# A change to a kernel

A Trainium2 kernel in Tile for eight cores. Each change is traced through the code before it is run; then its result is given, and at the end why.

## The inputs

From the reference program:

~~~python
D_MODEL = 2048
BATCH = 1
SEQ = 256
DEPTH = 2
MIX_WIDTH = D_MODEL
RWKV_WIDTH = MIX_WIDTH // 2
RWKV_HEAD = 64
RWKV_HEADS = RWKV_WIDTH // RWKV_HEAD
DECAY_LORA = 64
ICLR_LORA = 64
VRES_LORA = 32
GATE_LORA = 128
ATTN_WIDTH = MIX_WIDTH - RWKV_WIDTH
ATTN_HEAD = 128
ATTN_HEADS = ATTN_WIDTH // ATTN_HEAD
MOBA_BLOCK = 256
MOBA_TOPK = 3
QUERY_CHUNK = 16
ROPE_THETA = 10000.0
D_FF = 4 * D_MODEL
NORM_EPS = 1e-6
LNX_EPS = 64e-5
N_SHIFT = 3 * RWKV_WIDTH + DECAY_LORA + ICLR_LORA + GATE_LORA
N_IN = N_SHIFT + 3 * ATTN_WIDTH
kernel_name = 'hybrid_rwkv7_moba_sandwich'
_drawn_inputs = setup_float32
def setup_float32(seed: int = 0) -> dict:
    key = jax.random.key(0)
    ks = iter(jax.random.split(key, 32))
    nrm = lambda shape, scale: jax.random.normal(next(ks), shape, jnp.float32) * scale
    gain = lambda shape: 1.0 + nrm(shape, 0.05)
    unif = lambda shape: jax.random.uniform(next(ks), shape, jnp.float32)
    L, Lv, C = DEPTH, DEPTH - 1, RWKV_WIDTH
    return {
        'x': nrm((BATCH, SEQ, D_MODEL), 1.0),
        'norm_mix_pre': gain((L, D_MODEL)),
        'norm_mix_post': gain((L, D_MODEL)),
        'norm_mlp_pre': gain((L, D_MODEL)),
        'norm_mlp_post': gain((L, D_MODEL)),
        'w_in': nrm((L, D_MODEL, N_IN), D_MODEL ** -0.5),
        'w_in_vres': nrm((Lv, D_MODEL, VRES_LORA), D_MODEL ** -0.5),
        'shift_mu': unif((L, N_SHIFT)),
        'shift_mu_vres': unif((Lv, VRES_LORA)),
        'decay_w0': nrm((L, C), 0.5),
        'decay_w2': nrm((L, DECAY_LORA, C), 0.5 * DECAY_LORA ** -0.5),
        'iclr_a0': nrm((L, C), 0.5),
        'iclr_a2': nrm((L, ICLR_LORA, C), 0.5 * ICLR_LORA ** -0.5),
        'vres_v0': nrm((Lv, C), 0.5),
        'vres_v2': nrm((Lv, VRES_LORA, C), 0.5 * VRES_LORA ** -0.5),
        'gate_g2': nrm((L, GATE_LORA, C), GATE_LORA ** -0.5),
        'k_k': 0.85 + nrm((L, C), 0.05),
        'k_a': gain((L, C)),
        'r_k': nrm((L, RWKV_HEADS, RWKV_HEAD), 0.1),
        'lnx_gain': gain((L, C)),
        'lnx_bias': nrm((L, C), 0.01),
        'w_out': nrm((L, MIX_WIDTH, D_MODEL), MIX_WIDTH ** -0.5),
        'w_up': nrm((L, D_MODEL, D_FF), D_MODEL ** -0.5),
        'w_down': nrm((L, D_FF, D_MODEL), D_FF ** -0.5),
    }
def setup_float32(seed=0):
    import zlib
    import numpy as np
    out = dict(_drawn_inputs(seed))
    spreads = {}
    factors = {'k_k': 4.206, 'lnx_bias': 5.364}
    for name, (base, spread) in spreads.items():
        noise = np.random.default_rng([zlib.crc32(name.encode()), seed]).standard_normal(out[name].shape)
        drawn = base * np.exp(spread * noise) if base else spread * noise
        out[name] = __import__('jax').numpy.asarray(drawn.astype(out[name].dtype))
    for name, factor in factors.items():
        out[name] = (out[name] * factor).astype(out[name].dtype)
    return out
def setup_inputs():
    return {k: jnp.asarray(v).astype(jnp.bfloat16) for k, v in setup_float32(0).items()}
~~~

## The kernel

This version passes the check below. Parts that the changes do not touch are left out, as marked.

~~~python
import math
import numpy as np
import ml_dtypes
import concourse.bass as bass
import concourse.tile as tile
from concourse import mybir
BF = mybir.dt.bfloat16
F32 = mybir.dt.float32
I32 = mybir.dt.int32
AF = mybir.ActivationFunctionType
ALU = mybir.AluOpType
PSUM = bass.MemoryType.PSUM
PE_NS = 66
GROUPS = [list(range(8))]
DEPTH = 2
LOGW = math.exp(-0.5) * 0.5
MESH = ("core_a", "core_b", "hbm")
RING = 18
PLANS = []
class Op:
    __slots__ = ("eng", "fn", "dur", "lat", "acc", "deps", "succ", "prio", "start", "end", "idx", "nd", "ready", "hold", "name")
    def __init__(self, eng, fn, dur, lat, acc):
        self.eng, self.fn, self.dur, self.lat, self.acc = eng, fn, dur, lat, acc
        self.deps, self.succ = {}, []
        self.hold = None
def _box(ap):
    size = mybir.dt.size(ap.dtype)
    pat = list(ap.ap)
    row = pat[0][0]
    off = ap.offset
    p0, f0 = (off // row, off % row) if row else (0, off)
    ext = sum((n - 1) * st for st, n in pat[1:]) + 1
    return ap.tensor.name, p0, p0 + pat[0][1], f0 * size, (f0 + ext) * size
class Planner:
    LAT = {"PE": 195, "DVE": 150, "ACT": 165, "POOL": 100, "DMA": 1900, "X": 1900}
    def __init__(self):
        self.ops = []
        self.prev = {}
        self.slots = {}
    def track(self, key, bufs, t):
        lst = self.slots.setdefault(key, [])
        if len(lst) >= bufs:
            self.prev[t.name] = lst[-bufs]
        lst.append(t.name)
    def add(self, eng, fn, dur, reads, writes):
        op = Op(eng, fn, dur, self.LAT[eng], [(_box(a), False) for a in reads] + [(_box(a), True) for a in writes])
        self.ops.append(op)
        return op
    def dep(self, op, on, lat):
        if on is not op:
            op.deps[on] = max(op.deps.get(on, 0), lat)
    def lat(self, a, b):
        if a.eng == b.eng == "PE":
            return 0
        if a.eng == b.eng:
            return {"DVE": 127, "ACT": 127}.get(a.eng, a.lat)
        return a.lat
    def link(self):
        hist = {}
        first = {}
        bank = {}
        for op in self.ops:
            for (nm, p0, p1, f0, f1), wr in op.acc:
                h = hist.setdefault(nm, [])
                if nm in self.prev:
                    first.setdefault(nm, []).append(op)
                for (q0, q1, g0, g1, o, w) in h:
                    if (wr or w) and q0 < p1 and p0 < q1 and g0 < f1 and f0 < g1:
                        raw = w and not (wr and o.eng == op.eng == "PE")
                        self.dep(op, o, self.lat(o, op) if raw or o.eng != op.eng else 0)
            for (nm, p0, p1, f0, f1), wr in op.acc:
                h = hist[nm]
                if wr:
                    h[:] = [e for e in h if not (p0 <= e[0] and e[1] <= p1 and f0 <= e[2] and e[3] <= f1)]
                h.append((p0, p1, f0, f1, op, wr))
            if op.eng == "PE":
                nm = next(x[0] for x, wr in op.acc if wr)
                if nm in bank:
                    self.dep(op, bank[nm], op.deps.get(bank[nm], 0))
                bank[nm] = op
        users = {}
        for op in self.ops:
            for (nm, *_), wr in op.acc:
                users.setdefault(nm, set()).add(op)
        for nm, ops in first.items():
            for o in users.get(self.prev[nm], ()):
                for op in ops:
                    self.dep(op, o, self.lat(o, op) if o.eng != op.eng else 0)
    def plan(self):
        self.link()
        for i, op in enumerate(self.ops):
            op.idx = i
            op.nd = len(op.deps)
            op.ready = 0.0
        for op in self.ops:
            for d in op.deps:
                d.succ.append(op)
        order, stack = [], [o for o in self.ops if o.nd == 0]
        while stack:
            o = stack.pop()
            order.append(o)
            for c in o.succ:
                c.nd -= 1
                if c.nd == 0:
                    stack.append(c)
        assert len(order) == len(self.ops), "cycle"
        for o in reversed(order):
            o.prio = o.dur + max([c.deps[o] + c.prio for c in o.succ], default=0)
        for o in self.ops:
            o.nd = len(o.deps)
# ... lines 111 to 113 left out
        def push(o):
            e = "DMA" if o.eng == "X" else o.eng
            cand.setdefault(e, []).append(o)
            free.setdefault(e, 0.0)
        for o in self.ops:
# ... lines 119 to 121 left out
        while True:
            best = None
            for e, lst in cand.items():
# ... lines 125 to 127 left out
                if not pool:
                    continue
                t = max(free[e], min(o.ready for o in pool))
                if best is None or t < best[0]:
                    best = (t, e, pool)
# ... lines 133 to 135 left out
            if e == "DMA":
                o = min(pool, key=lambda o: (o.ready, o.idx))
            else:
                o = max((o for o in pool if o.ready <= t), key=lambda o: (o.prio, -o.idx))
            cand[e].remove(o)
            o.start, o.end = t, t + o.dur
            free[e] = o.end
            if lock.get(e) is o:
                del lock[e]
            if o.hold is not None:
                lock[e] = o.hold
            done.append((o.start, seq, o))
            seq += 1
            for c in o.succ:
                c.nd -= 1
                c.ready = max(c.ready, o.end + c.deps[o])
                if c.nd == 0:
                    push(c)
        assert len(done) == len(self.ops), (len(done), len(self.ops))
        done.sort(key=lambda d: d[:2])
        return [o for _, _, o in done]
class Rec:
    def __init__(self, pl, eng, real):
        self._pl, self._eng, self._real = pl, eng, real
    def __getattr__(self, m):
        fn = getattr(self._real, m)
        def rec(*a, **k):
            aps = [x for x in list(a) + list(k.values()) if isinstance(x, bass.AP)]
            out = k["out"] if "out" in k else a[0]
            writes = [out] + ([k["accum_out"]] if "accum_out" in k else [])
            reads = [x for x in aps if not any(x is w for w in writes)]
            n = out.free_size()
            f4 = out.dtype == F32 or any(x.dtype == F32 for x in reads)
            if self._eng == "PE":
                dur = 66 * n / 128 * (4 if reads and reads[0].dtype == F32 and m == "matmul" else 1)
                if m == "matmul" and not k.get("start"):
                    reads = reads + [out]
            elif self._eng == "DVE":
                dur = 66 + 1.04 * n * (1 if f4 else 0.5)
                if m == "scalar_tensor_tensor":
                    dur = 130 + 1.04 * n
# ... lines 177 to 180 left out
                if m == "bn_stats":
                    dur = 131
            else:
                dur = (52 if m == "copy" else 94) + 0.83 * n
                if "accum_out" in k:
                    dur += 93
                if isinstance(k.get("scale"), bass.AP) or isinstance(k.get("bias"), bass.AP):
                    dur += 93
            self._pl.add(self._eng, lambda: fn(*a, **k).ins.name, dur, reads, writes)
        return rec
def input_shard_spec():
    return {
        "w_up": (None, None, MESH),
        "w_down": (None, MESH, None),
        "decay_w0": (None, MESH),
        "decay_w2": (None, None, MESH),
        "iclr_a0": (None, MESH),
        "iclr_a2": (None, None, MESH),
        "vres_v0": (None, MESH),
        "vres_v2": (None, None, MESH),
        "gate_g2": (None, None, MESH),
        "k_k": (None, MESH),
        "k_a": (None, MESH),
        "r_k": (None, MESH, None),
        "lnx_gain": (None, MESH),
        "lnx_bias": (None, MESH),
    }
def _const_arrays():
    bf = ml_dtypes.bfloat16
    s = np.arange(128)[:, None]
    t = np.arange(128)[None, :]
    strict = (s < t).astype(np.float32)
    incl = (s <= t).astype(np.float32)
    c = {}
    c["ident"] = np.eye(128, dtype=np.float32).astype(bf)
    c["identf"] = np.eye(128, dtype=np.float32)
    c["msc"] = np.concatenate([strict, incl, strict, incl], axis=1).astype(bf)
    lv = []
    for b in (1, 2, 4, 8, 16, 32, 64):
        m = (s // (2 * b) == t // (2 * b)) & (t % (2 * b) < b) & (s % (2 * b) >= b)
        lv.append(m.astype(np.float32) + np.eye(128, dtype=np.float32))
    c["mlv"] = np.concatenate(lv, axis=1).astype(bf)
    c["mca"] = np.where(s >= t, 0.0, -1e30).astype(np.float32)
    half = 64
    inv = (np.float32(10000.0) ** (-np.arange(half, dtype=np.float32) / np.float32(half))).astype(np.float32)
    ang = np.arange(256, dtype=np.float32)[:, None] * inv[None, :]
    cos = np.cos(ang).T.astype(np.float32)
    sin = np.sin(ang).T.astype(np.float32)
    c["cos"] = np.concatenate([cos, cos], axis=0)
    c["sin"] = np.concatenate([sin, -sin], axis=0)
    b8 = (s // 8 == t // 8).astype(np.float32)
    hd = (s // 64 == np.arange(2)[None, :]).astype(np.float32).astype(bf)
    groups = {
        "pf": (np.float32, [("b8", b8)]),
        "pb": (bf, [("ident", c["ident"])]),
        "qb": (bf, [("hd", hd), ("msc", c["msc"]), ("mlv", c["mlv"])]),
        "qf": (np.float32, [("identf", c["identf"]), ("cos", c["cos"]), ("sin", c["sin"]), ("mca", c["mca"])]),
    }
    c = {}
    for g, (dt, items) in groups.items():
        c[g] = (np.concatenate([v.astype(dt) for _, v in items], axis=1), [(k, v.shape[1]) for k, v in items])
    return c
def kernel(tc, ins, outs):
    nc = tc.nc
    pl = Planner()
    V, S, T = Rec(pl, "DVE", nc.vector), Rec(pl, "ACT", nc.scalar), Rec(pl, "PE", nc.tensor)
    Sync = mybir.DependencyInfo(mybir.DependencyClass.Sync, mybir.DependencyReason.DATA)
    out = outs[0]
    x_in = ins["x"][:, :, :].rearrange("b s d -> (b s) d")
    out2 = out[:, :, :].rearrange("b s d -> (b s) d")
    pid = nc.sync.partition_id()
    from contextlib import ExitStack
    with ExitStack() as es:
        cp = es.enter_context(tc.tile_pool(name="const", bufs=1))
        wp = es.enter_context(tc.tile_pool(name="ring", bufs=RING))
        gp = es.enter_context(tc.tile_pool(name="gath", bufs=1))
        sp = es.enter_context(tc.tile_pool(name="work", bufs=1))
        pp = es.enter_context(tc.tile_pool(name="psum", bufs=1, space=PSUM))
        cur = [0]
        def alloc(pool, shape, dt, tag, bufs, name):
            t = pool.tile(shape, dt, tag=tag, bufs=bufs, name=name)
            pl.track((id(pool), tag), bufs, t[:].tensor)
            return t
        def bank(hf, tag, dt=F32):
            return alloc(pp, [128, 512 if dt == F32 else 1024], dt, f"{tag}_{hf}", 2 if tag == "m" else 1, f"{tag}_{hf}")
        def wk(shape, dt, tag, bufs=None):
            if bufs is None:
                bufs = 2 if shape[-1] <= 8 else 1
            return alloc(sp, shape, dt, f"{tag}_{cur[0]}", bufs, tag)
        def ring(shape, name):
            return alloc(wp, shape, BF, "w", RING, name)
        def dma(eng, out, in_, after=None):
            box = {}
            def issue():
                d = eng.dma_start(out=out, in_=in_)
                box["ins"] = d.ins
                if after is not None:
                    tc.add_manual_dep(d.ins, after[1]["ins"].name, Sync, reason="bounded prefetch")
            n = out.nbytes() / 330 * (2 if in_.ap[-1][1] * 2 < 512 else 1)
            op = pl.add("DMA", issue, max(n, 10), [], [out])
            if after is not None:
                pl.dep(op, after[0], 1900)
            if dmas:
                pl.dep(op, dmas[-1], 0)
            dmas.append(op)
            return op, box
        dmas = []
        def exchange(hf, dsts, srcs, how, **kw):
            def issue():
                with tc.collective(replica_groups=GROUPS, shared_outs=[d[:] for d in dsts], sems=len(dsts), stream=f"s{hf}") as cc:
                    for i, (d, x) in enumerate(zip(dsts, srcs)):
                        inc = cc.remote_dma_broadcast_einops(d[:], x, remote_sem=cc.sems[i], **{how[0]: how[1]}, **kw)
                        cc.wait_inc(cc.sems[i], inc, acquire=[d[:]])
            trig = pl.add("POOL", issue, 100, srcs, [])
            xs = []
            for d, x in zip(dsts, srcs):
                o = pl.add("X", lambda: None, 730, [x], [d[:]])
                pl.dep(o, trig, 400)
                xs.append(o)
            wait = pl.add("POOL", lambda: None, 60, [], [])
            for o in xs:
                pl.dep(wait, o, 1500)
            trig.hold = wait
        ca = _const_arrays()
        cdram = {k: nc.inline_tensor(v[0], name="c_" + k) for k, v in ca.items()}
        C = {}
        def load_const(g, eng):
            arr, items = ca[g]
            t = cp.tile(list(arr.shape), F32 if arr.dtype == np.float32 else BF, name="k_" + g)
            dma(eng, t[:], cdram[g][:, :])
            o = 0
            for k, n in items:
                C[k] = t[:, o:o + n]
                o += n
        X = {}
        XS = {}
        gains = {}
        def load_gain(name, l, eng):
            g = cp.tile([128, 256], BF, name=f"g_{name}{l}")
            src = ins[name][l, :].rearrange("(q e) -> q e", q=8).unsqueeze(0).to_broadcast((16, 8, 256))
            dma(eng, g[:], src)
            gains[name, l] = g
        xb = [cp.tile([128, 256], BF, name=f"xb{hf}") for hf in range(2)]
        def load_x(hf):
            src = x_in[bass.ds(pid * 16 + hf * 128, 16), :].rearrange("t (q e) -> (t q) e", q=8)
            dma(nc.sync, xb[hf][:], src)
        load_x(0)
        load_gain("norm_mix_pre", 0, nc.scalar)
        load_const("pf", nc.scalar)
        load_const("pb", nc.scalar)
        load_x(1)
        chain = []
        def ring_dma(dst, src):
            chain.append(dma(nc.sync, dst, src, chain[-2] if len(chain) >= 2 else None))
        W = {}
        def load_lora(l):
            for i in range(2):
                t = ring([128, 8, 256], "wl")
                ring_dma(t[:], ins["w_in"][l, i * 1024:(i + 1) * 1024, 3072:3328].rearrange("(c p) n -> p c n", p=128))
                W[l, "lora", i] = t
            if l == 1:
                W[l, "vres"] = cp.tile([128, 16, 32], BF, name="wvres")
                ring_dma(W[l, "vres"][:], ins["w_in_vres"][0, :, :].rearrange("(c p) n -> p c n", p=128))
        def load_col(l, nm):
            off = dict(r=0, k=1024, v=2048, q=3328, ka=4352, va=5376)[nm]
            t = ring([128, 16, 128], "wi")
            ring_dma(t[:], ins["w_in"][l, :, bass.ds(pid * 128 + off, 128)].rearrange("(c p) n -> p c n", p=128))
            W[l, nm] = t
        def load_out(l):
            for i in range(2):
                t = ring([128, 2048], "wo")
                ring_dma(t[:], ins["w_out"][l, bass.ds(pid * 128 + i * 1024, 128), :])
                W[l, "out", i] = t
        def load_mlp(l):
            for i in range(8):
                t = ring([128, 2, 1024], "wu")
                ring_dma(t[:], ins["w_up"][l, i * 256:(i + 1) * 256, :].rearrange("(c p) n -> p c n", p=128))
                W[l, "up", i] = t
            for i in range(8):
                t = ring([128, 2048], "wd")
                ring_dma(t[:], ins["w_down"][l, i * 128:(i + 1) * 128, :])
                W[l, "dn", i] = t
        load_lora(0)
        load_col(0, "k")
        prow = cp.tile([22, 128], BF, name="prow")
        V.memset(prow[:], 0.0)
        D = nc.sync
# ... lines 368 to 376 left out
        lw2 = cp.tile([128, 2, 2, 128], BF, name="lw2")
# ... lines 378 to 383 left out
        g2 = cp.tile([128, 2, 128], BF, name="g2")
        dma(D, g2[:], ins["gate_g2"][:, :, :].rearrange("l k n -> k l n"))
        v2 = cp.tile([32, 128], BF, name="v2")
        dma(D, v2[:], ins["vres_v2"][0, :, :])
        lnx = cp.tile([128, 4, 128], BF, name="lnx")
        dma(D, lnx[:, 0:2, :], ins["lnx_gain"][:, :].unsqueeze(0).to_broadcast((128, 2, 128)))
        dma(D, lnx[:, 2:4, :], ins["lnx_bias"][:, :].unsqueeze(0).to_broadcast((128, 2, 128)))
        for nm in ("v", "q", "ka", "va"):
            load_col(0, nm)
        load_out(0)
        for k in ("norm_mix_post", "norm_mlp_pre", "norm_mlp_post"):
            load_gain(k, 0, D)
        load_mlp(0)
        load_gain("norm_mix_pre", 1, D)
        load_lora(1)
        for nm in ("k", "r", "v", "q", "ka", "va"):
            load_col(1, nm)
        for k in ("norm_mix_post", "norm_mlp_pre", "norm_mlp_post"):
            load_gain(k, 1, D)
        load_out(1)
        load_mlp(1)
        ident, identf = C["ident"], C["identf"]
        onesf = cp.tile([128, 128], F32, name="onesf")
        V.memset(onesf[:], 1.0)
        pv = cp.tile([128, 22], F32, name="pv")
        dv = cp.tile([128, 9], F32, name="dv")
        om = cp.tile([128, 22], F32, name="om")
        rkb = cp.tile([128, 2, 2], BF, name="rkb")
        def params():
            pt = bank(1, "m", BF)
            T.transpose(pt[:, 0:22], prow[:], ident[0:22, 0:22])
            V.tensor_copy(pv[:], pt[:, 0:22])
            V.tensor_scalar(dv[:, 0:4], pv[:, 10:14], 0.5, None, ALU.mult)
            V.tensor_scalar(dv[:, 4:6], pv[:, 16:18], 0.5, None, ALU.mult)
            V.tensor_scalar(dv[:, 6:8], pv[:, 16:18], -0.5, 1.0, ALU.mult, ALU.add)
            V.tensor_scalar(dv[:, 8:9], pv[:, 20:21], 0.5, None, ALU.mult)
            V.tensor_scalar(om[:], pv[:], -1.0, 1.0, ALU.mult, ALU.add)
            for l in range(2):
                V.tensor_scalar(rkb[:, l, :], C["hd"], pv[:, 18 + l:19 + l], None, ALU.mult)
        def rsqrt(dst, xh, n, tag, fill=()):
            fill = list(fill)
            def slot():
                if fill:
                    fill.pop(0)()
            yi = wk([128, n], I32, tag + "_yi")
            V.tensor_scalar(yi[:], xh.bitcast(I32), -0.5, float(0x5F3759DF - (1 << 22)), ALU.mult, ALU.add)
            slot()
            y = yi[:].bitcast(F32)
            for it in range(2):
                q = wk([128, n], F32, tag + f"_q{it}")
                for j in range(n):
                    V.scalar_tensor_tensor(q[:, j:j + 1], y[:, j:j + 1], xh[:, j:j + 1], y[:, j:j + 1], ALU.mult, ALU.mult)
                slot()
                yn = dst if it else wk([128, n], F32, tag + "_y")[:]
                V.scalar_tensor_tensor(yn, q[:], 1.5, y, ALU.subtract, ALU.mult)
                slot()
                y = yn
            while fill:
                slot()
        def send_h(hf, xg, rs2):
            h = [wk([128, 128], BF, f"h{i}") for i in range(2)]
            hs = [wk([128, 8, 16], BF, f"hs{i}{hf}") for i in range(2)]
            S.activation(h[0][:], xg[:, 0:128], AF.Copy, scale=rs2)
            V.tensor_scalar(h[1][:], xg[:, 128:256], rs2, None, ALU.mult)
            for i in range(2):
                ps = bank(hf, "z" + str(i), BF)
                T.transpose(ps[:, 0:128], h[i][:], ident[:])
                (V.tensor_copy if i else S.copy)(hs[i][:].rearrange("p q t -> p t q"), ps[:, 0:128].rearrange("p (t q) -> p t q", q=8))
            g = [alloc(gp, [128, 8, 128], BF, f"g{hf}{i}", 1, f"g{hf}{i}") for i in range(2)]
            exchange(hf, g, [x[:].rearrange("p q t -> p (q t)") for x in hs], ("repeat", "R p f -> S p R f"))
            return g
        CN = 0.5 / 2048.0
        def first_norm(hf):
            X[hf] = wk([128, 256], F32, f"x{hf}", 2)
            V.tensor_copy(X[hf][:], xb[hf][:])
            junk = wk([128, 256], BF, "junk")
            XS[hf] = wk([128, 1], F32, f"xs{hf}")
            S.activation(junk[:], X[hf][:], AF.Square, accum_out=XS[hf][:])
            xg = wk([128, 256], F32, "xg")
            V.tensor_tensor(xg[:], X[hf][:], gains["norm_mix_pre", 0][:], ALU.mult)
            ps = bank(hf, "m")
            T.matmul(ps[:, 0:1], lhsT=C["b8"], rhs=XS[hf][:], start=True, stop=True)
            xh = wk([128, 1], F32, "xh")
            V.tensor_scalar(xh[:], ps[:, 0:1], CN, 0.5e-6, ALU.mult, ALU.add)
            rs = wk([128, 1], F32, "rs")
            rsqrt(rs[:], xh[:], 1, "n")
            return send_h(hf, xg, rs[:])
        def reduce_norm(hf, ob, gpost, l, gnext, lnext):
            last = gnext is None
            rc = [alloc(gp, [128, 8, 128], BF, f"rc{hf}{i}", 1, f"rc{hf}{i}") for i in range(2)]
            exchange(hf, rc, [x[:] for x in ob], ("rearrange", "R (S t) (q e) -> S (t q) R e"), sizes=dict(t=16, q=8))
            yield 0, 1500
            G1 = gains[gpost, l]
            x = X[hf]
            og = wk([128, 256], F32, f"og{hf}")
            ps = bank(hf, "m")
            for i in range(2):
                cs = slice(128 * i, 128 * i + 128)
                t1 = wk([128, 4, 128], BF, "t1")
                V.tensor_tensor(t1[:], rc[i][:, 0:4, :], rc[i][:, 4:8, :], ALU.add)
                t2 = wk([128, 2, 128], BF, "t2")
                V.tensor_tensor(t2[:], t1[:, 0:2, :], t1[:, 2:4, :], ALU.add)
                o = wk([128, 128], F32, f"o{i}")
                V.tensor_tensor(o[:], t2[:, 0, :], t2[:, 1, :], ALU.add)
                sq = wk([128, 3], F32, f"sq{i}")
                junk = wk([128, 256], BF, "junk")
                S.activation(junk[:, 0:128], o[:], AF.Square, accum_out=sq[:, 0:1])
                V.tensor_tensor(og[:, cs], o[:], G1[:, cs], ALU.mult)
                if not last:
                    junk2 = wk([128, 256], BF, "junk2")
                    V.scalar_tensor_tensor(junk2[:, 0:128], x[:, cs], 2.0, og[:, cs], ALU.mult, ALU.mult, accum_out=sq[:, 1:2])
                    S.activation(junk[:, 128:256], og[:, cs], AF.Square, accum_out=sq[:, 2:3])
                nq = 1 if last else 3
                T.matmul(ps[:, 0:nq], lhsT=C["b8"], rhs=sq[:, 0:nq], start=i == 0, stop=i == 1)
                if i == 0:
                    yield 30, 900
            if not last:
                T.matmul(ps[:, 4:5], lhsT=C["b8"], rhs=XS[hf][:], start=True, stop=True)
            xh = wk([128, 1], F32, "xh")
            V.tensor_scalar(xh[:], ps[:, 0:1], CN, 0.5e-6, ALU.mult, ALU.add)
            rs = wk([128, 1], F32, "rs")
            if last:
                rsqrt(rs[:], xh[:], 1, "n")
                xn = wk([128, 256], BF, "xo")
                V.scalar_tensor_tensor(xn[:], og[:], rs[:], x[:], ALU.mult, ALU.add)
                xo = ring([128, 8, 256], f"xo{hf}")
                exchange(hf, [xo], [xn[:]], ("repeat", "R p f -> S p R f"))
                dst = out2[hf * 128:(hf + 1) * 128, :].rearrange("(R t) (q e) -> (t q) R e", R=8, q=8)
                pl.add("DMA", lambda: nc.sync.dma_start(out=dst, in_=xo[:]), 1600, [xo[:]], [])
                return
            s4 = wk([128, 2], F32, "s4")
            V.tensor_scalar(s4[:], ps[:, 1:3], CN, None, ALU.mult)
            s1 = wk([128, 1], F32, "s1")
            rsqrt(rs[:], xh[:], 1, "n",
                  fill=[lambda: V.tensor_scalar(s1[:], ps[:, 4:5], CN, 0.5e-6, ALU.mult, ALU.add)])
            aa = wk([128, 1], F32, "aa")
            V.scalar_tensor_tensor(aa[:], s4[:, 1:2], rs[:], s4[:, 0:1], ALU.mult, ALU.add)
            xn = wk([128, 256], F32, f"x{hf}", 2)
            V.scalar_tensor_tensor(xn[:], og[:], rs[:], x[:], ALU.mult, ALU.add)
            X[hf] = xn
            xh2 = wk([128, 1], F32, "xh2")
            V.scalar_tensor_tensor(xh2[:], aa[:], rs[:], s1[:], ALU.mult, ALU.add)
            xg = wk([128, 256], F32, "xg")
            rs2 = wk([128, 1], F32, "rs2")
            rsqrt(rs2[:], xh2[:], 1, "n",
                  fill=[lambda: V.tensor_tensor(xg[:], xn[:], gains[gnext, lnext][:], ALU.mult)])
            Gt[hf] = send_h(hf, xg, rs2[:])
            junk = wk([128, 256], BF, "junk")
            XS[hf] = wk([128, 1], F32, f"xs{hf}")
            S.activation(junk[:], xn[:], AF.Square, accum_out=XS[hf][:])
            yield 300, 6500
        def mm16(dst, wget, g, step=4):
            for c in range(16):
                T.matmul(dst, lhsT=wget(2 * (c % 8) + c // 8), rhs=g[c // 8][:, :, (c % 8) * 16:(c % 8) * 16 + 16], start=c == 0, stop=c == 15)
                if c % step == step - 1:
                    yield step * PE_NS, 0
        def cols(w, n):
            i, q0 = n // 2, 4 * (n % 2)
            return w[:].rearrange("p (q i e) -> p q i e", q=8, i=2)[:, q0:q0 + 4, i, :]
        VF = {}
        ST = {}
        ZM = {}
        KR = {}
        VT = {}
        Gt = {}
        def shift(l, hf, name, src, mc, dt, tag, rows=128):
            zm = wk([128, 129], F32, f"zm{hf}{name}")
            if hf == 0:
                V.memset(zm[0:rows, 0:1], 0.0)
            else:
                V.tensor_copy(zm[0:rows, 0:1], ZM[l, name][0:rows, 128:129])
            ZM[l, name] = zm
            S.activation(zm[0:rows, 1:129], src, AF.Copy, scale=pv[0:rows, mc:mc + 1])
            o = wk([128, 128], dt, tag)
            V.scalar_tensor_tensor(o[0:rows, :], src, om[0:rows, mc:mc + 1], zm[0:rows, 0:128], ALU.mult, ALU.add)
            return o
        def mix(l, hf):
            g = Gt[hf]
# ... lines 562 to 583 left out
            sq = wk([128, 128], BF, f"sqk{hf}")
            S.activation(sq[:], k[:], AF.Square, scale=pv[:, 14 + l:15 + l])
            ta = wk([128, 128], F32, f"ta{hf}")
            S.activation(ta[:], pu[:, 128:256], AF.Tanh, bias=dv[:, 2 + l:3 + l], scale=0.5)
# ... lines 588 to 605 left out
            xh = wk([128, 2], F32, "kxh")
            V.tensor_scalar(xh[:], pk[:, 0:2], 1e-24, 0.5, ALU.max, ALU.mult)
            rn = wk([128, 2], F32, "rn")
            m = wk([128, 128], F32, "m")
# ... lines 610 to 622 left out
            V.tensor_tensor(ar[:, 128:256], r[:], Pm[:, 1:129], ALU.mult)
            v = shift(l, hf, "v", brv[:, 128:256], 3 * l + 2, F32, f"v{hf}" if l else f"vf{hf}")
            yield from mm_attn_q(l, hf, g)
            prn = bank(hf, "m")
# ... lines 627 to 633 left out
            LT = []
            for h in range(2):
# ... lines 636 to 639 left out
                V.tensor_tensor(lt[:], pz[:, 0:128], C["msc"][:, 0:128], ALU.mult)
                LT.append(lt)
            sg = side(l, hf, locals())
            next(sg)
            yield 140, 400
            TU = []
            for h in range(2):
# ... lines 647 to 650 left out
                V.tensor_tensor(tu[:, 0:128], pz[:, 0:128], C["mlv"][:, 0:128], ALU.mult)
                TU.append(tu)
            next(sg)
            yield 200, 400
# ... lines 655 to 660 left out
            for b in range(1, 7):
                zz = []
                for h in range(2):
# ... lines 664 to 667 left out
                    V.tensor_tensor(z1[:], pz[:, 0:128], C["mlv"][:, b * 128:b * 128 + 128], ALU.mult)
                    zz.append(z1)
                next(sg, None)
                yield 270, 350
                for h in range(2):
# ... lines 673 to 675 left out
                    if b < 6:
                        T.matmul(pz[:, 0:128], lhsT=TU[h][:, 128:256], rhs=zz[h][:], start=True, stop=True)
                        S.copy(tn[:], pz[:, 0:256])
                    else:
                        S.copy(tn[:, 128:256], pz[:, 128:256])
                    TU[h] = tn
# ... lines 682 to 685 left out
            E = SIDE[l, hf]
# ... lines 687 to 709 left out
            def cent(h):
                c0, c1 = 64 * h, 64 * h + 64
                V.scalar_tensor_tensor(ee[:, c0:c1], py[:, c0:c1], mv[:, h, 0:1], E["lgg"][:, c0:c1], ALU.subtract, ALU.mult)
# ... lines 713 to 731 left out
            for n in range(4):
                a = bank(hf, ("m", "z0", "m", "z1")[n])
                T.matmul(a[:], lhsT=E["ya"][:], rhs=cols(W[l, "out", 1], n), start=True, stop=False)
                T.matmul(a[:], lhsT=yr[:], rhs=cols(W[l, "out", 0], n), start=False, stop=True)
                (S.copy if n % 2 else V.tensor_copy)(ob[n // 2][:, (n % 2) * 512:(n % 2) * 512 + 512], a[:])
                yield 525, 0
            yield from reduce_norm(hf, ob, "norm_mix_post", l, "norm_mlp_pre", l)
        AT = {}
        SIDE = {}
        def mm_attn_q(l, hf, g):
            AT[hf] = bank(hf, "m")
            yield from mm16(AT[hf][:, 0:128], lambda c: W[l, "q"][:, c, :], g)
        def mm_attn_kv(l, hf, g):
            yield from mm16(AT[hf][:, 128:256], lambda c: W[l, "ka"][:, c, :], g)
            yield from mm16(AT[hf][:, 256:384], lambda c: W[l, "va"][:, c, :], g)
            qk = wk([128, 256], F32, f"qk{hf}")
            S.copy(qk[:], AT[hf][:, 0:256])
            va = wk([128, 128], BF, f"va{hf}")
            S.copy(va[:], AT[hf][:, 256:384])
            AT[hf] = (qk, va)
        def side(l, hf, L):
# ... lines 753 to 755 left out
            E = {}
# ... lines 757 to 760 left out
            if l == 0:
                VF[hf] = v
            else:
                d = wk([128, 128], F32, "vdd")
                V.tensor_tensor(d[:], VF[hf][:], v[:], ALU.subtract)
# ... lines 766 to 772 left out
            SM = [None, None]
            E["SM"] = SM
            yield
            def scores(h):
                a, z = 64 * h, 64 * h + 64
                ps = bank(hf, "m")
                T.matmul(ps[:, 0:128], lhsT=bk[a:z, 0:128], rhs=ar[a:z, 128:256], start=True, stop=True)
                T.matmul(ps[:, 128:384], lhsT=bk[a:z, 128:256], rhs=ar[a:z, :], start=True, stop=True)
                sm = wk([128, 384], BF, f"sm{h}{hf}")
                V.tensor_tensor(sm[:], ps[:, 0:384], C["msc"][:, 128:512], ALU.mult)
                SM[h] = sm
# ... lines 784 to 809 left out
            S.activation(gt[:], gd[:], AF.Tanh, scale=0.5)
            yield
            qr = wk([128, 128], BF, f"qr{hf}")
            V.tensor_tensor(qr[:], rt[:, 0, :], rcs[:, 0, :], ALU.add)
            V.tensor_tensor(KR[l][:, t0:t0 + 128], rt[:, 1, :], rcs[:, 1, :], ALU.add)
            gsg = wk([128, 128], BF, f"gsg{hf}")
            V.tensor_scalar(gsg[:], gt[:], 0.5, 0.5, ALU.mult, ALU.add)
            yield
            n = 128 * (hf + 1)
            psc = bank(hf, "m")
            T.matmul(psc[:, 0:n], lhsT=qr[:], rhs=KR[l][:, 0:n], start=True, stop=True)
            sc = wk([128, 256], F32, f"sc{hf}")
            V.tensor_tensor(sc[:, t0:t0 + 128], psc[:, t0:t0 + 128], C["mca"], ALU.add)
            if hf:
                S.copy(sc[:, 0:128], psc[:, 0:128])
            yield
            nm = wk([128, 1], F32, "nm")
            V.reduce_max(nm[:], sc[:, 0:n], axis=mybir.AxisListType.X)
            scale = 128 ** -0.5
            nb = wk([128, 1], F32, "nb")
            V.tensor_scalar(nb[:], nm[:], -scale, None, ALU.mult)
            pe = wk([128, 256], BF, f"pe{hf}")
            sme = wk([128, 1], F32, f"sme{hf}")
            S.activation(pe[:, 0:n], sc[:, 0:n], AF.Exp, bias=nb[:], scale=scale, accum_out=sme[:])
            rk2 = wk([128, 128], BF, f"rk2{hf}")
            V.tensor_tensor(rk2[:], r[:], k2[:], ALU.mult)
            yield
            pgt = bank(hf, "m")
            T.matmul(pgt[:, 0:128], lhsT=gsg[:], rhs=g2[:, l, :], start=True, stop=True)
            T.matmul(pgt[:, 128:130], lhsT=rk2[:], rhs=rkb[:, l, :], start=True, stop=True)
            gb = wk([128, 130], F32, f"gb{hf}")
            S.copy(gb[:], pgt[:, 0:130])
            ri = wk([128, 1], F32, "ri")
            V.reciprocal(ri[:], sme[:])
            pn = wk([128, 256], BF, f"pn{hf}")
            V.tensor_scalar(pn[:, 0:n], pe[:, 0:n], ri[:], None, ALU.mult)
            yield
            ppt = bank(hf, "m", BF)
            for i in range(hf + 1):
                T.transpose(ppt[:, i * 128:(i + 1) * 128], pn[:, i * 128:(i + 1) * 128], ident[:])
            pT = wk([128, 256], BF, f"pT{hf}")
            S.copy(pT[:, 0:n], ppt[:, 0:n])
            lgg = wk([128, 128], F32, f"lgg{hf}")
            V.tensor_tensor(lgg[:], gb[:, 0:128], lnx[:, l, :], ALU.mult)
            E["lgg"] = lgg
            yield
            po = bank(hf, "m")
            for i in range(hf + 1):
                T.matmul(po[:, 0:128], lhsT=VT[l][:, i, :], rhs=pT[:, i * 128:(i + 1) * 128], start=i == 0, stop=i == hf)
            ya = wk([128, 128], BF, f"ya{hf}")
            S.copy(ya[:], po[:, 0:128])
            E["ya"] = ya
            b1 = wk([128, 128], F32, f"b1{hf}")
            for h in range(2):
                c0, c1 = 64 * h, 64 * h + 64
                V.scalar_tensor_tensor(b1[:, c0:c1], tk[:, 0, c0:c1], gb[:, 128 + h:129 + h], lnx[:, 2 + l, c0:c1], ALU.mult, ALU.add)
            yield
            bb = wk([128, 128], F32, f"bb{hf}")
            V.tensor_tensor(bb[:], b1[:], gb[:, 0:128], ALU.mult)
            E["bb"] = bb
            sb = None
            pg = bank(hf, "m")
            if hf == 1:
                sb = wk([128, 128], BF, "sb")
                V.memset(sb[:], 0.0)
                for h in range(2):
                    a, zz = 64 * h, 64 * h + 64
                    V.tensor_scalar(sb[a:zz, a:zz], ST[l][a:zz, a:zz], L["Qm"][a:zz, 0:1], None, ALU.mult)
                T.matmul(pg[:, 0:128], lhsT=ar[:, 0:128], rhs=sb[:], start=True, stop=False, skip_group_check=True)
            E["sb"] = sb
            for h in range(2):
                T.matmul(pg[:, 64 * h:64 * h + 64], lhsT=SM[h][:, 128:256], rhs=tk[:, 0, 64 * h:64 * h + 64],
                         start=hf == 0, stop=True, skip_group_check=True)
            gs = wk([128, 128], BF, f"gs{hf}")
            S.copy(gs[:], pg[:, 0:128])
            E["gs"] = gs
            yield
        def mlp(l, hf):
            g = Gt[hf]
            u = [wk([128, 4, 128], BF, f"u{hf}{n}") for n in range(2)]
            for n in range(2):
                a = bank(hf, "m")
                for j in range(4):
                    jj = n * 4 + j
                    yield from mm16(a[:, j * 128:(j + 1) * 128], lambda c: W[l, "up", c // 2][:, c % 2, jj * 128:(jj + 1) * 128], g)
                r = wk([128, 512], F32, "relu")
                V.tensor_scalar(r[:], a[:], 0.0, None, ALU.max)
                S.activation(u[n][:].rearrange("p j t -> p (j t)"), r[:], AF.Square)
                yield 0, 0
            yield 0, 1000
            ob = [wk([128, 1024], BF, f"ob{hf}{i}") for i in range(2)]
            for n in range(4):
                a = bank(hf, ("z0", "z1", "m", "m")[n])
                for j in range(8):
                    T.matmul(a[:], lhsT=u[j // 4][:, j % 4, :], rhs=cols(W[l, "dn", j], n), start=j == 0, stop=j == 7)
                    yield 263, 0
                (V.tensor_copy if n % 2 else S.copy)(ob[n // 2][:, (n % 2) * 512:(n % 2) * 512 + 512], a[:])
                yield 0, 0
            if l == DEPTH - 1:
                yield from reduce_norm(hf, ob, "norm_mlp_post", l, None, None)
            else:
                yield from reduce_norm(hf, ob, "norm_mlp_post", l, "norm_mix_pre", l + 1)
        def stream(hf):
            for l in range(DEPTH):
                yield from mix(l, hf)
                yield from mlp(l, hf)
        for hf in range(2):
            cur[0] = hf
            Gt[hf] = first_norm(hf)
        params()
        for hf in range(2):
            cur[0] = hf
            for _ in stream(hf):
                pass
        ET = mybir.EngineType
        plan = pl.plan()
        PLANS.append(plan)
        with tc.manual_schedule(engines={ET.PE, ET.Activation, ET.DVE, ET.Pool}):
            for op in plan:
                op.name = op.fn()
~~~

## The check

Each version is built for the chip and then run in the instruction-level simulator with its race detector on. The run must end, and the outputs must be finite and agree with the reference within bounds. A version can fail by a data race, a semaphore race, a deadlock, NaN or inf, wrong values, a read of memory that it has not written, or a refusal by the build. The simulator fills memory that was never written with NaN and refuses most reads of bytes that still belong to an earlier tile. Tile gives a tile its slot at its first write; tiles of one tag take their slots in the order in which the code first writes them, while other ready work may be reordered; a deadlock over slots is found when the kernel is built.

## Change 1, to the kernel above

~~~diff
--- before.py
+++ after.py
@@ -15,8 +15,132 @@
 DEPTH = 2
 LOGW = math.exp(-0.5) * 0.5
 MESH = ("core_a", "core_b", "hbm")
-RING = 18
+RING = 24
 PLANS = []
+SHARE = {
+    "xg_0": "c1024_0_0",
+    "qk0_0": "c1024_0_0",
+    "sc0_0": "c1024_0_0",
+    "t1_0": "c1024_0_0",
+    "u00_0": "c1024_0_0",
+    "xg_1": "c1024_0_1",
+    "qk1_1": "c1024_0_1",
+    "sc1_1": "c1024_0_1",
+    "t1_1": "c1024_0_1",
+    "u10_1": "c1024_0_1",
+    "sm00_0": "c1024_1_0",
+    "og0_0": "c1024_1_0",
+    "u01_0": "c1024_1_0",
+    "sm01_1": "c1024_1_1",
+    "og1_1": "c1024_1_1",
+    "u11_1": "c1024_1_1",
+    "h0_0": "c256_0_0",
+    "hs00_0": "c256_0_0",
+    "lo10_0": "c256_0_0",
+    "sqk0_0": "c256_0_0",
+    "va0_0": "c256_0_0",
+    "gt0_0": "c256_0_0",
+    "rk20_0": "c256_0_0",
+    "ya0_0": "c256_0_0",
+    "h0_1": "c256_0_1",
+    "hs01_1": "c256_0_1",
+    "lo11_1": "c256_0_1",
+    "sqk1_1": "c256_0_1",
+    "va1_1": "c256_0_1",
+    "gt1_1": "c256_0_1",
+    "rk21_1": "c256_0_1",
+    "ya1_1": "c256_0_1",
+    "h1_0": "c256_1_0",
+    "hs10_0": "c256_1_0",
+    "lt00_0": "c256_1_0",
+    "sa0_0": "c256_1_0",
+    "yr0_0": "c256_1_0",
+    "vd0_0": "c256_1_0",
+    "h1_1": "c256_1_1",
+    "hs11_1": "c256_1_1",
+    "lt01_1": "c256_1_1",
+    "sa1_1": "c256_1_1",
+    "y51_1": "c256_1_1",
+    "yr1_1": "c256_1_1",
+    "vd1_1": "c256_1_1",
+    "lt10_0": "c256_2_0",
+    "y50_0": "c256_2_0",
+    "vb0_0": "c256_3_0",
+    "qr0_0": "c256_3_0",
+    "gs0_0": "c256_3_0",
+    "vb1_1": "c256_3_1",
+    "qr1_1": "c256_3_1",
+    "sb_1": "c256_3_1",
+    "gsg1_1": "c256_6_1",
+    "gs1_1": "c256_6_1",
+    "junk_0": "c512_0_0",
+    "lo_0": "c512_0_0",
+    "gd0_0": "c512_0_0",
+    "pe0_0": "c512_0_0",
+    "pT0_0": "c512_0_0",
+    "b10_0": "c512_0_0",
+    "ee_0": "c512_0_0",
+    "t2_0": "c512_0_0",
+    "xo_0": "c512_0_0",
+    "k1_1": "c512_2_1",
+    "pn1_1": "c512_2_1",
+    "lgg1_1": "c512_2_1",
+    "vd2_1": "c512_2_1",
+    "ta1_1": "c512_3_1",
+    "k21_1": "c512_3_1",
+    "bb1_1": "c512_3_1",
+    "ta0_0": "c512_6_0",
+    "k20_0": "c512_6_0",
+    "pn0_0": "c512_6_0",
+    "lgg0_0": "c512_6_0",
+    "st1_0": "c512_6_0",
+    "rnb1_1": "c512_7_1",
+    "kn_1": "c512_7_1",
+    "bk0_0": "c512_9_0",
+    "kr1_0": "c512_9_0",
+    "junk_1": "c516_0_1",
+    "zm1w_1": "c516_0_1",
+    "zm1g_1": "c516_0_1",
+    "zm1k_1": "c516_0_1",
+    "tw_1": "c516_0_1",
+    "Pm1_1": "c516_0_1",
+    "pe1_1": "c516_0_1",
+    "pT1_1": "c516_0_1",
+    "b11_1": "c516_0_1",
+    "ee_1": "c516_0_1",
+    "t2_1": "c516_0_1",
+    "zm1x_1": "c516_0_1",
+    "vdd_1": "c516_0_1",
+    "vn_1": "c516_0_1",
+    "xo_1": "c516_0_1",
+    "cs1_1": "c516_4_1",
+    "qa1_1": "c516_4_1",
+    "tw_0": "c516_5_0",
+    "Pm0_0": "c516_5_0",
+    "cs0_0": "c516_7_0",
+    "qa0_0": "c516_7_0",
+    "bb0_0": "c516_7_0",
+    "vd2_0": "c516_7_0",
+    "Qm0_0": "c516_8_0",
+    "rnb0_0": "c516_8_0",
+    "kn_0": "c516_8_0",
+    "vt1_0": "c516_8_0",
+    "zm1r_1": "c516_8_1",
+    "ar1_1": "c516_8_1",
+    "lo_1": "c520_1_1",
+    "gd1_1": "c520_1_1",
+    "gb1_1": "c520_1_1",
+    "o0_1": "c520_1_1",
+    "junk2_1": "c520_1_1",
+    "o1_1": "c520_1_1",
+    "k0_0": "c520_4_0",
+    "gb0_0": "c520_4_0",
+    "o0_0": "c520_4_0",
+    "junk2_0": "c520_4_0",
+    "o1_0": "c520_4_0",
+    "vdd_0": "c520_4_0",
+    "vn_0": "c520_4_0",
+}
 class Op:
     __slots__ = ("eng", "fn", "dur", "lat", "acc", "deps", "succ", "prio", "start", "end", "idx", "nd", "ready", "hold", "name")
     def __init__(self, eng, fn, dur, lat, acc):
@@ -266,7 +390,8 @@
         def wk(shape, dt, tag, bufs=None):
             if bufs is None:
                 bufs = 2 if shape[-1] <= 8 else 1
-            return alloc(sp, shape, dt, f"{tag}_{cur[0]}", bufs, tag)
+            t = f"{tag}_{cur[0]}"
+            return alloc(sp, shape, dt, SHARE.get(t, t), 1 if t in SHARE else bufs, tag)
         def ring(shape, name):
             return alloc(wp, shape, BF, "w", RING, name)
         def dma(eng, out, in_, after=None):
@@ -470,7 +595,7 @@
             return send_h(hf, xg, rs[:])
         def reduce_norm(hf, ob, gpost, l, gnext, lnext):
             last = gnext is None
-            rc = [alloc(gp, [128, 8, 128], BF, f"rc{hf}{i}", 1, f"rc{hf}{i}") for i in range(2)]
+            rc = [alloc(gp, [128, 8, 128], BF, f"g{hf}{i}", 1, f"rc{hf}{i}") for i in range(2)]
             exchange(hf, rc, [x[:] for x in ob], ("rearrange", "R (S t) (q e) -> S (t q) R e"), sizes=dict(t=16, q=8))
             yield 0, 1500
             G1 = gains[gpost, l]
@@ -892,9 +1017,7 @@
                 for j in range(4):
                     jj = n * 4 + j
                     yield from mm16(a[:, j * 128:(j + 1) * 128], lambda c: W[l, "up", c // 2][:, c % 2, jj * 128:(jj + 1) * 128], g)
-                r = wk([128, 512], F32, "relu")
-                V.tensor_scalar(r[:], a[:], 0.0, None, ALU.max)
-                S.activation(u[n][:].rearrange("p j t -> p (j t)"), r[:], AF.Square)
+                V.scalar_tensor_tensor(u[n][:].rearrange("p j t -> p (j t)"), a[:], 0.0, a[:], ALU.max, ALU.mult)
                 yield 0, 0
             yield 0, 1000
             ob = [wk([128, 1024], BF, f"ob{hf}{i}") for i in range(2)]
@@ -923,7 +1046,7 @@
                 pass
         ET = mybir.EngineType
         plan = pl.plan()
-        PLANS.append(plan)
+        PLANS.append((plan, pl))
         with tc.manual_schedule(engines={ET.PE, ET.Activation, ET.DVE, ET.Pool}):
             for op in plan:
                 op.name = op.fn()
~~~

### Trace

1. The hunks in order.
 - `RING = 18` becomes 24: pool "ring", tag "w", slots of 4096 B per partition.
 - `SHARE` is added: a map from the work tag with its half suffix to a common tag.
 - `wk` looks up `SHARE.get(t, t)` and forces one buffer for a mapped tag.
 - `rc` moves from tag `rc{hf}{i}` to tag `g{hf}{i}` in pool "gath".
 - In `mlp`, the "relu" tile, the DVE max and the ACT Square go; one DVE `scalar_tensor_tensor` on the PSUM bank `a` writes `u[n]`.
 - `PLANS.append((plan, pl))` stores a pair.

2. Ring. Each layer allocates 2 lora, 6 columns, 2 out and 16 mlp tiles, so 26; two layers give 52, and the two `xo` tiles take indices 52 and 53. With 24 slots, tile 24 follows tile 0, tile 28 follows tile 4 and `xo` at 52 follows tile 28. Tile 28 is a layer-1 column, read in `mix(1, 0)` and `mix(1, 1)`; `xo` is written only at the end of `mlp(1, hf)`. Does any of those reads need `xo`? No: nothing reads `xo` except the output store. The bounded prefetch `chain[-2]` is untouched, and a weight waits on an older tile than before. No loop of waits is made here.

3. Space. The ring grows by 6 x 4096 = 24576 B. The four `rc` tiles of 2048 B save 8192 B and the two relu tiles 4096 B. The shares add more: the two `c1024_0` tags put five tiles of 1024 B in one slot each and save 8192 B; `c512_0_0` puts nine in one and saves about 4 KiB; `c516_0_1` puts sixteen in one and saves over 6 KiB. The remaining tags together save well beyond the missing 2 KiB or so. The sum falls, so space is not the issue.

4. `rc` in the slot of `g`. Shape [128, 8, 128] BF equals that of `g`. First use: `g` of `first_norm`, read by `mm16` in `mix(0, hf)`; then `rc`. The trigger lists only `srcs` as reads, so could the remote writes start while `g` is still read? The sources are `ob`, which come from `E["ya"]` and `yr`; the visible projections q, ka and va all flow into these. The next turn: `g` of `send_h` follows `rc`; its sources `hs` need `rs2`, which needs `sq` of both i, which needs `t1`, the only reader of `rc`. Then `mlp` reads `g`, and `ob` needs `u` from every `mm16`. Data order puts the last local read before each trigger. Between cores, `shared_outs` already covered reuse of one `g` slot at each layer, and the collective's ready signal belongs to the new tile's slot.

5. `SHARE`, half 0, tag `c1024_0_0`: `xg`, `qk0`, `sc0`, `t1`, `u00`. `xg` is read by `S.activation(h[0]...)` and the DVE scale, before `mix`. `qk` precedes `qr`, and `sc` is written after `qr` through `psc`. `sc` ends at the Exp; `t1` ends at `t2`; the second `t1` follows the first; then `xg`; then `u00`, whose last read precedes `ob` and so the next `t1`. Does any instruction read one tile and write the next in the same slot? `sc` is made from PSUM and `C["mca"]`, so none is printed.

6. Tag `c512_0_0`. Chain: `gd`, `pe`, `pT`, `b1`, `ee`, `t2`, `junk`. `pe` is read by `pn`, before `pT`; `pT` is read by `po` matmuls, before `b1`; `b1` is read for `bb`, before `ee` is used in `cent`. In `reduce_norm`, `o` reads `t2` before `junk` is first written, and at i=1 `t2` follows both `junk` writes. Tag `c520_4_0`: `o0` is read by Square and by `og` before `junk2`; `o1` follows `junk2`. Order holds.

7. Tag `c256_0_0`: `h0`, `hs00`, ..., `gt0`, `rk20`, `ya0`. `hs00` copies from PSUM after the transpose has read `h0`. `gt` is read by `gsg`, before `rk2`; `rk2` ends at the `pgt` matmul, before `ya`. Where `zm1w`, `zm1g` and `zm1k` share `c516_0_1`, each `zm` is read only inside its own `shift` call, since `ZM` of half 1 has no later reader. The pairs `rnb`/`kn`, `ta`/`k2` and `vdd`/`vn` are written on lines partly left out; their overlap cannot be settled.

8. Planner. `track` uses the mapped tag and the forced buffer count of 1, so `prev` names the actual predecessor. `link` makes every access of the new tile depend on every user of `prev`; an overlap would end in `assert len(order) == len(self.ops), "cycle"`. Nothing printed yields one.

9. The new MLP instruction: `V.scalar_tensor_tensor(u[n][:].rearrange("p j t -> p (j t)"), a[:], 0.0, a[:], ALU.max, ALU.mult)`. Shapes: `a` is [128, 512] F32 in one bank, `u[n]` is [128, 4, 128] BF seen as [128, 512]. The algebra max(a,0)*a is relu squared. Bank `a` is complete: four column ranges of 128, sixteen matmuls each, before the read. WAR on the bank is kept by the read list of `Rec`, since both inputs appear in `aps`.

10. Is this operand pair legal for the engine? `a = bank(hf, "m")` comes from pool "psum", so both tensor inputs are in PSUM. The Trainium skill's PSUM page allows a VectorE instruction at most one tensor input from PSUM; given two, trn2 reads the second as zeros with no error. The removed code met the rule: `tensor_scalar` had one PSUM input, and Square read SBUF. Other printed DVE calls also pair PSUM with SBUF, as `cent` does with `py` and `E["lgg"]`.

11. Consequence with the second input zero: max(a,0) x 0 = 0, so `u00` and `u01` are zero in both layers. The down product is then 0; in `reduce_norm`, `ps` is 0, `xh` is 0.5e-6, `rs` stays finite, `og` x `rs` is 0 and `xn` equals `x`. Both MLP contributions vanish, and the output is finite but lacks them.

12. Removed block: the relu tile and its DVE-to-ACT wait go together, and `u[n]` has the same later readers. `PLANS` is not read in the printed lines.

13. Weighing. Ring, space, `rc` and the printed shares close; the hidden pairs of step 7 remain possible faults only. The two-PSUM operand is met on every schedule, from the first `mlp`. Whether it is refused at the build, or accepted without the zero effect by the simulator, is not fixed by the code; the stated chip behaviour gives silent zeros. The forecast is finite wrong values.

Verdict before the run: it gives wrong values (chance of passing: 36 in 100).

### Result

The version was refused by the build.

~~~text
AssertionError: scalar_tensor_tensor: in0 and in1 cannot both be in PSUM; an instruction reads at most one non-scalar input from PSUM (copy one to SBUF first)
~~~

## Trying a fix

Step 10 found this fault: the message's in0 and in1 are the two `a[:]` operands of the new call in `mlp`, both from pool "psum". Maximum and square need one PSUM input each; doing the maximum within `a` adds no SBUF tile.

~~~diff
--- before.py
+++ after.py
@@ -1018,5 +1018,6 @@
                     jj = n * 4 + j
                     yield from mm16(a[:, j * 128:(j + 1) * 128], lambda c: W[l, "up", c // 2][:, c % 2, jj * 128:(jj + 1) * 128], g)
-                V.scalar_tensor_tensor(u[n][:].rearrange("p j t -> p (j t)"), a[:], 0.0, a[:], ALU.max, ALU.mult)
+                V.tensor_scalar(a[:], a[:], 0.0, None, ALU.max)
+                S.activation(u[n][:].rearrange("p j t -> p (j t)"), a[:], AF.Square)
                 yield 0, 0
             yield 0, 1000
~~~

Each instruction now reads one PSUM tensor, and the in-place write is F32 with the same access pattern. The DVE-to-ACT dependency on `a` is tracked, and the next matmul group starts afresh. No SBUF space is added. The remaining risk lies in what the refusal hid: the shared work tags with left-out lines, the `rc` slots and the final space total. The plan already passed its cycle assertion, which favours a pass. Chance of passing: 82 in 100.

The patched version passed the check.

The run confirms that the refusal is gone and that the larger ring, the shared tags and the `rc` slots pass together; no hunk was tested alone, and the patched version was not run on a chip. The patch cures the fault. It gives up the one-instruction form: the ACT Square returns and bank `a` is held until it ends, but the relu tile stays removed. No other printed call needs mending.

## Why change 1 failed

The Trainium skill's PSUM page sets the deciding rule: a VectorE instruction may take at most one tensor input from PSUM, and the immediate 0.0 does not count. Before the change, `V.tensor_scalar(r[:], a[:], 0.0, None, ALU.max)` read one PSUM tensor and the Square read `r` from SBUF. `Rec` records the call as a lambda, so the refusal comes at `op.name = op.fn()`, after `pl.plan()` has returned.

On a chip. The build refuses this version, so no program exists and nothing reaches a chip.

The trace in hindsight. Step 10 found the cause. Steps 11 and 13 then went wrong. Step 11 took the skill's account of silicon, the second input read as zeros, for the way the check would fail, and step 13 left the build "not fixed by the code" and forecast wrong values. The check names "a refusal by the build" among its failures, and the operand's memory space is known when the instruction is built, so an illegal operand can be refused there, before any value exists. What the chip does with such an instruction is a separate question from whether the builder accepts it.

Step 3 is also loose: it speaks of a "missing 2 KiB" without a total. Its own listed sums, 8192 + 4096 + 8192 B and about 10 KiB, already exceed 24576 B, so no 2 KiB is missing. It also miscounts `c516_0_1`: the map puts fifteen tags there, not sixteen, though at about 512 B each the saving is still over 6 KiB. Step 7 leaves pairs open; the patched version keeps those entries and passed the check. Step 8 overstates the planner's guard in saying that an overlap would end in the "cycle" assertion. `dep` drops an edge from an op to itself, so one instruction that reads the old tile and writes the new one makes no cycle there, and a late reader of the old tile that does not depend on the new one is only planned earlier.

To carry over. When a change adds or alters a VectorE instruction, as by fusing two steps into one, check which memory each tensor input is in, and count a PSUM bank passed as both inputs as two; ask whether the builder refuses such a pair before asking what values it would give.
